# A change to a kernel

A Trainium2 kernel in Tile. Each change is traced through the code before it is run; then its result is given, and at the end why.

## The inputs

From the reference program:

~~~python
D_MODEL = 2048
BATCH = 1
SEQ = 1024
DEPTH = 1
N_MIXERS = 4
MIX_WIDTH = D_MODEL
RMS_EPS = 1e-6
NEG_INF = -1e30
S5_GROUP = 16
S5_GROUPS = MIX_WIDTH // S5_GROUP
S5_STATE = 64
S5_DT_MIN = 1e-3
S5_DT_MAX = 1e-1
DIFF_HEADS = 16
DIFF_HEAD_DIM = MIX_WIDTH // (2 * DIFF_HEADS)
Q_BLOCK = 128
MOBA_HEADS = 16
MOBA_HEAD_DIM = MIX_WIDTH // MOBA_HEADS
MOBA_BLOCK = 256
MOBA_TOPK = 3
MOBA_Q_CHUNK = 16
SWA_Q_HEADS = 32
SWA_KV_HEADS = 4
SWA_HEAD_DIM = MIX_WIDTH // SWA_Q_HEADS
SWA_WINDOW = 128
kernel_name = 'hybrid_s5_diff_moba_swa_trunk'
_drawn_inputs = setup_inputs
def setup_inputs(seed: int = 0) -> dict:
    key = jax.random.key(seed)
    ks = jax.random.split(key, 32)
    f32 = jnp.float32
    d, e = D_MODEL, MIX_WIDTH
    n_a, n_b, n_c, n_d = (_n_layers_of(0), _n_layers_of(1), _n_layers_of(2), _n_layers_of(3))
    g, p, c = S5_GROUPS, S5_STATE, S5_GROUP
    def nrm(k, shape, scale):
        return jax.random.normal(k, shape, f32) * scale
    swa_cols = SWA_Q_HEADS * SWA_HEAD_DIM + 2 * SWA_KV_HEADS * SWA_HEAD_DIM + e
    n_idx = jnp.arange(p, dtype=f32)
    return {
        'x': nrm(ks[0], (BATCH, SEQ, d), 1.0),
        'pre_norm': 1.0 + nrm(ks[1], (DEPTH, d), 0.02),
        'post_norm': 1.0 + nrm(ks[2], (DEPTH, d), 0.02),
        's5_w_in': nrm(ks[3], (n_a, d, 2 * e), d ** -0.5),
        's5_a_re': -0.5 + nrm(ks[4], (n_a, g, p), 0.01),
        's5_a_im': math.pi * n_idx + nrm(ks[5], (n_a, g, p), 0.01),
        's5_log_dt': jax.random.uniform(ks[6], (n_a, g), f32, math.log(S5_DT_MIN), math.log(S5_DT_MAX)),
        's5_b_re': nrm(ks[7], (n_a, g, p, c), (2 * c) ** -0.5),
        's5_b_im': nrm(ks[8], (n_a, g, p, c), (2 * c) ** -0.5),
        's5_c_re': nrm(ks[9], (n_a, g, c, p), 0.5),
        's5_c_im': nrm(ks[10], (n_a, g, c, p), 0.5),
        's5_d': nrm(ks[11], (n_a, e), 1.0),
        's5_w_glu': nrm(ks[12], (n_a, e, e), e ** -0.5),
        's5_b_glu': nrm(ks[13], (n_a, e), 0.01),
        's5_w_out': nrm(ks[14], (n_a, e, d), e ** -0.5),
        'diff_w_in': nrm(ks[15], (n_b, d, 4 * e), d ** -0.5),
        'diff_lq1': nrm(ks[16], (n_b, DIFF_HEAD_DIM), 0.1),
        'diff_lk1': nrm(ks[17], (n_b, DIFF_HEAD_DIM), 0.1),
        'diff_lq2': nrm(ks[18], (n_b, DIFF_HEAD_DIM), 0.1),
        'diff_lk2': nrm(ks[19], (n_b, DIFF_HEAD_DIM), 0.1),
        'diff_subln': 1.0 + nrm(ks[20], (n_b, 2 * DIFF_HEAD_DIM), 0.02),
        'diff_w_out': nrm(ks[21], (n_b, e, d), e ** -0.5),
        'moba_w_in': nrm(ks[22], (n_c, d, 4 * e), d ** -0.5),
        'moba_w_out': nrm(ks[23], (n_c, e, d), e ** -0.5),
        'swa_w_in': nrm(ks[24], (n_d, d, swa_cols), d ** -0.5),
        'swa_sinks': nrm(ks[25], (n_d, SWA_Q_HEADS), 0.5),
        'swa_w_out': nrm(ks[26], (n_d, e, d), e ** -0.5),
    }
def setup_inputs(seed=0):
    import zlib
    import numpy as np
    out = dict(_drawn_inputs(seed))
    spreads = {}
    factors = {'post_norm': 3.904, 's5_a_re': 8.0, 's5_b_glu': 8.0}
    for name, (base, spread) in spreads.items():
        noise = np.random.default_rng([zlib.crc32(name.encode()), seed]).standard_normal(out[name].shape)
        drawn = base * np.exp(spread * noise) if base else spread * noise
        out[name] = jnp.asarray(drawn.astype(out[name].dtype))
    for name, factor in factors.items():
        out[name] = (out[name] * factor).astype(out[name].dtype)
    return out
~~~

## The kernel

This version passes the check below. Parts that the changes do not touch are left out, as marked.

~~~python
import math
from collections import deque
from contextlib import ExitStack
import concourse.bass as bass
import concourse.tile as tile
from concourse import mybir
from concourse._compat import with_exitstack
F32 = mybir.dt.float32
F32R = mybir.dt.float32r
I32 = mybir.dt.int32
AF = mybir.ActivationFunctionType
OP = mybir.AluOpType
AX = mybir.AxisListType
EPS = 1e-6
NS = 8
NK = 128
GC = 16
# ... lines 18 to 33 left out
    op(v.tensor_scalar, r, n, -0.693359375, None, op0=OP.mult)
    op(v.tensor_tensor, r, r, xc, op=OP.add)
    op(v.tensor_scalar, p, n, 2.12194440e-4, None, op0=OP.mult)
    op(v.tensor_tensor, r, r, p, op=OP.add)
    _poly(op, v, p, r, [1.9875691500e-4, 1.3981999507e-3, 8.3334519073e-3, 4.1665795894e-2,
                        1.6666665459e-1, 5.0000001201e-1])
    op(v.tensor_tensor, p, p, r, op=OP.mult)
    op(v.tensor_tensor, p, p, r, op=OP.mult)
    op(v.tensor_tensor, p, p, r, op=OP.add)
    op(v.tensor_scalar, p, p, 1.0, None, op0=OP.add)
    op(v.tensor_scalar, e, n, 127.0, 2.0 ** 23, op0=OP.add, op1=OP.mult)
    op(v.tensor_tensor, out, p, e.bitcast(F32), op=OP.mult)
def _rsqrt(nc, pool, dst, var, tag, n=1, k=1.0, meanwhile=None):
    v = nc.vector
    r = pool.tile([128, n], F32, name=tag + "_r")
    t = pool.tile([128, n], F32, name=tag + "_t")
    nc.scalar.activation(r, var, AF.Sqrt)
    if meanwhile is not None:
        meanwhile()
    v.reciprocal(r, r)
    v.tensor_tensor(t, r, r, op=OP.mult)
    v.tensor_tensor(t, t, var, op=OP.mult)
    v.tensor_scalar(t, t, -0.5 * k, 1.5 * k, op0=OP.mult, op1=OP.add)
    v.tensor_tensor(dst, r, t, op=OP.mult)
@with_exitstack
def s5_trunk_kernel(ctx: ExitStack, tc: tile.TileContext, x, pre_norm, post_norm, w_in, a_re, a_im,
                    log_dt, b_re, b_im, c_re, c_im, d_skip, w_glu, b_glu, w_out, out):
    nc = tc.nc
    v, act, pe = nc.vector, nc.scalar, nc.tensor
    D = x.shape[2]
    KT = D // 128
    G = D // GC
    HB = G // 4
    E2 = 2 * D
    x, out = x[0], out[0]
    w_in, w_glu, w_out = w_in[0], w_glu[0], w_out[0]
    consts = ctx.enter_context(tc.tile_pool(name="consts", bufs=1))
    actp = ctx.enter_context(tc.tile_pool(name="acts", bufs=4 * KT))
    wp = ctx.enter_context(tc.tile_pool(name="weights", bufs=3))
    ev = ctx.enter_context(tc.tile_pool(name="evac", bufs=3))
    ps = ctx.enter_context(tc.tile_pool(name="psum", bufs=4, space=bass.MemoryType.PSUM))
    dram = ctx.enter_context(tc.tile_pool(name="scratch", bufs=1, space=bass.MemoryType.DRAM))
# ... lines 76 to 95 stand in the diff
                       ap=[[n, GC], [GC * n, 8], [1, 512]])
    def load_piece(i, ahead=False):
# ... lines 98 to 119 stand in the diff
            hv = h.rearrange("p (j c g) -> p j c g", j=4, c=GC)
            lv = l.rearrange("p (j c g) -> p j c g", j=4, c=GC)
        act.activation(hv, rv, AF.Copy)
        v.tensor_tensor(lv, rv, hv.bitcast(F32), op=OP.subtract)
        hi_t[i], lo_t[i] = h, l
    ident = consts.tile([128, 128], F32)
    kio = consts.tile([128, 128], F32)
    cmask = consts.tile([128, GC], F32)
    sgn = consts.tile([128, 1], F32)
    hpi = consts.tile([128, 1], F32)
    nc.gpsimd.iota(kio, pattern=[[1, 128]], base=0, channel_multiplier=-1,
                   allow_small_or_imprecise_dtypes=True)
    v.tensor_scalar(ident, kio, 0.0, None, op0=OP.is_equal)
    nc.gpsimd.iota(kio, pattern=[[1, 128]], base=0, channel_multiplier=0,
                   allow_small_or_imprecise_dtypes=True)
    v.tensor_tensor(cmask, ident[:, 0:16], ident[:, 32:48], op=OP.add)
    v.tensor_tensor(cmask, cmask, ident[:, 64:80], op=OP.add)
    v.tensor_tensor(cmask, cmask, ident[:, 96:112], op=OP.add)
    v.memset(sgn[0:64], 1.0)
    v.memset(sgn[64:128], -1.0)
    v.memset(hpi, math.pi / 2)
    gain = consts.tile([128, KT], F32)
    bhalf = consts.tile([128, KT], F32)
    dcol = consts.tile([128, HB], F32)
    tab2 = consts.tile([128, 3, G // 2], F32)
    tab_d = dram.tile([128, HB, 264], F32, name="tab_d")
    pw_d = dram.tile([8, G, 2, NP], F32, name="pw_d")
    bb_d = dram.tile([GC, G, 2, NP], F32, name="bb_d")
# ... lines 148 to 153 stand in the diff
    NQ = KT // 4
    p0 = ExitStack()
    keep = p0.enter_context(tc.tile_pool(name="keep", bufs=1))
    p0s = ExitStack()
    sm = p0s.enter_context(tc.tile_pool(name="small", bufs=1))
    ldt = sm.tile([G, 1], F32, name="ldt")
    lr = sm.tile([G, NP], F32, name="lr")
    li = sm.tile([G, NP], F32, name="li")
    gtmp = sm.tile([2 * KT, 128], F32, name="gtmp")
    dtmp = sm.tile([HB, 4, 32], F32, name="dtmp")
    rstd = sm.tile([128, NS], F32, name="rstd")
    var = sm.tile([128, NS], F32, name="var")
    ssq = sm.tile([128, NS, NQ], F32, name="ssq")
    act.activation(rstd[:, 0:1], hpi, AF.Sqrt)
    nc.gpsimd.dma_start(gtmp[:KT], pre_norm[0].rearrange("(k p) -> k p", p=128))
    nc.gpsimd.dma_start(gtmp[KT:], b_glu[0].rearrange("(k p) -> k p", p=128))
    v.memset(dtmp, 0.0)
    nc.gpsimd.dma_start(dtmp[:, :, :GC], d_skip[0].rearrange("(h j c) -> h j c", j=4, c=GC))
    hT = {}
    dg = {}
    xa = {}
    for s in range(4):
        for c in range(NQ):
            t = actp.tile([128, 512], F32, name="act")
            nc.sync.dma_start(t, xk[s][:, c * 512:(c + 1) * 512])
            xa[s, c] = t
    load_piece(0)
    for t, src in ((ldt, log_dt.rearrange("a g -> g a")), (lr, a_re[0]), (li, a_im[0])):
        nc.sync.dma_start(t, src)
    load_piece(1)
    load_piece(2)
    load_piece(3)
    for half in range(2):
        for kt in range(KT):
            hT[kt, half] = (actp.tile([128, 512], F32R, name="act"), actp.tile([128, 512], F32R, name="act"))
    p0x = ExitStack()
    xp = p0x.enter_context(tc.tile_pool(name="xload", bufs=4))
    def load_x(s):
        t = xp.tile([128, D], F32, name="x_t")
        nc.sync.dma_start(t, xk[s])
        for c in range(NQ):
            xa[s, c] = t[:, c * 512:(c + 1) * 512]
    sqa = ev.tile([128, 512], F32, name="ev_t", bufs=2)
    sqv = ev.tile([128, 512], F32, name="ev")
    dga = ev.tile([128, 512], F32, name="ev")
    def sq_x(s, c):
        if c % 2 == 0:
            act.activation(sqa, xa[s, c], AF.Square, accum_out=ssq[:, s, c:c + 1])
        else:
            v.scalar_tensor_tensor(sqv, xa[s, c], 1.0, xa[s, c], op0=OP.mult, op1=OP.mult,
                                   accum_out=ssq[:, s, c:c + 1])
    def rstd_x(s0, n):
        c = slice(s0, s0 + n)
        v.tensor_reduce(var[:, c], ssq[:, c], axis=AX.X, op=OP.add)
        v.tensor_scalar(var[:, c], var[:, c], 1.0 / D, EPS, op0=OP.mult, op1=OP.add)
        _rsqrt(nc, sm, rstd[:, c], var[:, c], "xr%d" % n, n)
# ... lines 210 to 212 left out
    def scale_x(s, c):
        if (s + c) % 2 == 0:
            act.activation(xa[s, c], xa[s, c], AF.Copy, scale=rstd[:, s:s + 1])
        else:
            v.tensor_scalar(xa[s, c], xa[s, c], rstd[:, s:s + 1], None, op0=OP.mult)
    def trans_x(half, kt, bk=None, js=(0, 1, 2, 3)):
        if kt >= KT:
            return
        pb = bank("s") if bk is None else bk
        c, o = divmod(kt * 128, 512)
        for j in js:
            po, xi = pb[:, j * 128:(j + 1) * 128], xa[4 * half + j, c][:, o:o + 128]
            if half == 0:
# ... lines 226 to 228 left out
        if js[-1] < 3:
            return pb
        h, l = hT[kt, half]
        act.activation(h, pb, AF.Copy, scale=gain[:, kt:kt + 1])
        v.scalar_tensor_tensor(l, pb, gain[:, kt:kt + 1], h.bitcast(F32), op0=OP.mult, op1=OP.subtract)
    ops = deque()
    def chain(lst):
        def op(f, *a, **k):
            lst.append(lambda: f(*a, **k))
        return op
    gp = nc.gpsimd
    def small(name):
        return sm.tile([G, NP], F32, name=name)
    def merge(a, b):
        while a or b:
            for q in (a, b):
                if q:
                    ops.append(q.popleft())
    op = chain(ops)
    den, t4 = small("den"), small("t4")
    op(gp.tensor_tensor, den, lr, lr, op=OP.mult)
    op(gp.tensor_tensor, t4, li, li, op=OP.mult)
    op(gp.tensor_tensor, den, den, t4, op=OP.add)
# ... lines 252 to 254 left out
    op(gp.tensor_scalar, th, li, dt, None, op0=OP.mult)
    op(gp.tensor_scalar, lrdt, lr, dt, None, op0=OP.mult)
    qa, qb = deque(), deque()
# ... lines 258 to 263 left out
    op(gp.tensor_tensor, r_, r_, th, op=OP.add)
    for c in (-4.837512969970703125e-4, -7.54978995489188e-8):
        op(gp.tensor_scalar, z_, n_, c, None, op0=OP.mult)
        op(gp.tensor_tensor, r_, r_, z_, op=OP.add)
    op(gp.tensor_tensor, z_, r_, r_, op=OP.mult)
    sn, cs = small("sn"), keep.tile([G, NP], F32, name="cs")
    _poly(op, gp, sn, z_, [-1.9515295891e-4, 8.3321608736e-3, -1.6666654611e-1])
    op(gp.tensor_tensor, sn, sn, z_, op=OP.mult)
    op(gp.tensor_tensor, sn, sn, r_, op=OP.mult)
    op(gp.tensor_tensor, sn, sn, r_, op=OP.add)
# ... lines 274 to 276 left out
    op(gp.tensor_tensor, cs, cs, z_, op=OP.mult)
    op(gp.tensor_scalar, cs, cs, -0.5, None, op0=OP.add)
    op(gp.tensor_tensor, cs, cs, z_, op=OP.mult)
    op(gp.tensor_scalar, cs, cs, 1.0, None, op0=OP.add)
    op = chain(qb)
    m_, am, cq, sq_ = small("m_"), small("am"), small("cq"), keep.tile([G, NP], F32, name="sq_")
    op(gp.tensor_scalar, m_, n_, 0.25, MAGIC, op0=OP.mult, op1=OP.add)
    op(gp.tensor_scalar, m_, m_, -MAGIC, None, op0=OP.add)
    op(gp.tensor_scalar, m_, m_, -4.0, None, op0=OP.mult)
    op(gp.tensor_tensor, m_, m_, n_, op=OP.add)
    op(gp.tensor_scalar, am, m_, 0.0, 2.0, op0=OP.is_gt, op1=OP.mult)
    op(gp.tensor_scalar, am, am, -1.0, None, op0=OP.add)
    op(gp.tensor_tensor, am, am, m_, op=OP.mult)
    op(gp.tensor_scalar, cq, am, -1.0, 1.0, op0=OP.mult, op1=OP.add)
    op(gp.tensor_scalar, sq_, am, -1.0, 2.0, op0=OP.mult, op1=OP.add)
    op(gp.tensor_tensor, sq_, sq_, m_, op=OP.mult)
# ... lines 293 to 303 left out
    op(gp.tensor_tensor, ta[:, 0], ta[:, 0], tb[:, 0], op=OP.subtract)
# ... lines 305 to 310 left out
    op(gp.tensor_tensor, t3, am1, lr, op=OP.mult)
    op(gp.tensor_tensor, t4, ab_i, li, op=OP.mult)
    op(gp.tensor_tensor, t3, t3, t4, op=OP.add)
    op(gp.tensor_tensor, t4, am1, li, op=OP.mult)
    op(gp.tensor_tensor, fr, t3, den, op=OP.mult)
    op(gp.tensor_tensor, t3, ab_i, lr, op=OP.mult)
    op(gp.tensor_tensor, t3, t3, t4, op=OP.subtract)
    op(gp.tensor_tensor, fi, t3, den, op=OP.mult)
    ch = keep.tile([G, 3, NP], F32, name="ch")
    tau = sn
    op(gp.tensor_tensor, am, mag, mag, op=OP.mult)
    op(gp.tensor_scalar, tau, r_, 4.0 / math.pi, None, op0=OP.mult)
    op(gp.tensor_tensor, am, am, am, op=OP.mult)
    op(gp.tensor_scalar, m_, tau, MAGIC, -MAGIC, op0=OP.add, op1=OP.add)
    op(gp.tensor_tensor, ch[:, 0], am, am, op=OP.mult)
    op(gp.tensor_tensor, tau, tau, m_, op=OP.subtract)
    op(gp.tensor_scalar, ch[:, 1], tau, 96.0, -96.0, op0=OP.add, op1=OP.add)
    op(gp.tensor_tensor, ch[:, 2], tau, ch[:, 1], op=OP.subtract)
# ... lines 329 to 331 left out
    for lo_, n in ((1, 1), (2, 2), (4, 4)):
        sa = slice(1, 1 + n)
        so = slice(1 + lo_, 1 + lo_ + n)
# ... lines 335 to 338 left out
        op(gp.tensor_tensor, pr[:, so], ta[:, :n], tb[:, :n], op=OP.subtract)
# ... lines 340 to 343 left out
    def params(n):
        for _ in range(n):
            if ops:
                ops.popleft()()
# ... lines 348 to 354 left out
    def vec_rest():
        pb = bank("s")
        pe.transpose(pb[:, :2 * KT], bperm, ident[:2 * KT, :2 * KT])
        v.tensor_scalar(bhalf, pb[:, KT:2 * KT], 0.5, None, op0=OP.mult)
# ... lines 359 to 362 left out
    def prep():
        while not x_done:
            yield
        p0x.close()
        p0s.close()
        p1 = ExitStack()
        big = p1.enter_context(tc.tile_pool(name="prep", bufs=1))
        craw = big.tile([G, GC, 2, NP], F32, name="tabA")
        brw = big.tile([G, 2, NP, GC], F32, name="tabB")
# ... lines 372 to 386 left out
        for f, p in enumerate((pr, pi)):
            po = pst[:, :, f].rearrange("p h g t -> p t h g")
            for t0 in range(0, 9, 4):
# ... lines 390 to 394 left out
                act.activation(po[:NP, t0:t0 + nt], pv, AF.Copy)
# ... lines 396 to 398 left out
        def transposed(src, st, scale):
            o = st.rearrange("p h g c -> p c h g")
            for c0 in range(0, GC, 4):
                pb = bank("s")
                for j in range(4):
                    pe.transpose(pb[:, j * G:(j + 1) * G], src(c0 + j), ident[:G, :G])
                pv = pb[:, :4 * G].rearrange("p (c h g) -> p c h g", c=4, g=4)
                act.activation(o[:, c0:c0 + 4], pv, AF.Copy, scale=scale)
                yield pv, slice(c0, c0 + 4)
        for _ in range(YA):
            yield
        st = big.tile([128, HB, 2, 4, GC], F32, name="st12")
# ... lines 411 to 416 left out
        bb = big.tile([G, GC, 2, NP], F32, name="tabA")
# ... lines 418 to 420 left out
        for c0 in (0, 8):
            sl = slice(c0, c0 + 8)
            for o, a, b, op in ((0, 0, 1, OP.subtract), (1, 1, 0, OP.add)):
                t1 = ev.tile([128, 512], F32, name="ev_t", bufs=2).rearrange("g (c p) -> g c p", c=8)[:G]
                t2 = ev.tile([128, 512], F32, name="ev").rearrange("g (c p) -> g c p", c=8)[:G]
# ... lines 426 to 431 left out
        st = big.tile([128, HB, 4, GC], F32, name="st3")
        for _ in range(YB):
            yield
        for _ in transposed(lambda c: bb[:, c].rearrange("g a p -> g (a p)"), st, 1.0):
            yield
        nc.gpsimd.dma_start(tab_d[:, :, 128:192], st.rearrange("p h g c -> p h (g c)"))
        zpad = ev.tile([128, 128], F32, name="ev_t", bufs=2)
# ... lines 439 to 441 left out
        p1.close()
        p0.close()
        yield
    s5s = ExitStack()
    s5 = None
    S_b = []
    def s5_begin():
        nonlocal s5
        s5 = s5s.enter_context(tc.tile_pool(name="s5", bufs=1))
        t = s5.tile([128, 4, NK], F32, name="S")
        v.memset(t, 0.0)
        S_b.append(t)
    C0 = math.sqrt(2.0 / math.pi)
    rot = [128, 2, 2, NK]
    def s5_steps(h):
        st = {}
        blk, o = divmod(h, 2)
        def tab():
            st["t"] = s5.tile([128, 264], F32, name="tab", bufs=2)
            nc.sync.dma_start(st["t"], tab_d[:, h])
        def tab_in():
# ... lines 463 to 466 left out
            nc.sync.dma_start(st["P"].rearrange("p g f n -> p (g f n)"),
                              bass.AP(tensor=a.tensor, offset=a.offset, ap=[[n, 8], [0, GC], [1, 512]]))
            a = bb_d[0, 4 * h]
            nc.sync.dma_start(st["B"].rearrange("p g f n -> p (g f n)"),
                              bass.AP(tensor=a.tensor, offset=a.offset, ap=[[0, 8], [n, GC], [1, 512]]))
        def out_coef(part):
            t = st["t"]
            def cf(i):
                return t[:, 192 + 36 * i:228 + 36 * i].rearrange("p (g t) -> p g t", g=4)[:, :, :, None] \
                    .to_broadcast([128, 4, 9, GC])
            def fld(f):
                return t[:, 64 * f:64 * f + 64].rearrange("p (g c) -> p g c", g=4)[:, :, None, :] \
                    .to_broadcast([128, 4, 9, GC])
            if part == 0:
                st["Q"] = s5.tile([128, 4, 9, GC], F32, name="Q", bufs=2)
                v.tensor_tensor(st["Q"], cf(0), fld(0), op=OP.mult)
            elif part == 1:
                st["tmp"] = s5.tile([128, 4, 9, GC], F32, name="otmp")
# ... lines 485 to 487 left out
        def in_coef(part):
# ... lines 489 to 493 left out
            elif part == 1:
                st["wb"] = s5.tile(shp, F32, name="rotsb")
                v.tensor_tensor(st["wb"], P[:, :, 1:2].to_broadcast(shp), B, op=OP.mult)
            else:
                W = st["W1"] = s5.tile([128, 4, 2, NP], F32, name="W1", bufs=2)
                v.tensor_tensor(W[:, :, 0], st["wa"][:, :, 0], st["wb"][:, :, 1], op=OP.subtract)
                v.tensor_tensor(W[:, :, 1], st["wa"][:, :, 1], st["wb"][:, :, 0], op=OP.add)
        def phase(i):
# ... lines 502 to 505 left out
            if i < 2:
# ... lines 507 to 510 left out
                v.scalar_tensor_tensor(w[:, i], kio, f1, m[:, i], op0=OP.mult, op1=OP.subtract)
# ... lines 512 to 515 left out
        def sincos():
            w, m = st["w"], st["m"]
            c = s5.tile([128, 2, NK], F32, name="cos", bufs=2)
            s = s5.tile([128, 2, NK], F32, name="sin", bufs=2)
            act.activation(w, w, AF.Abs)
            act.activation(m, m, AF.Abs)
            act.activation(c, w, AF.Sin, bias=hpi, scale=-2.0 * math.pi)
            act.activation(s, m, AF.Sin, bias=hpi, scale=-2.0 * math.pi)
# ... lines 524 to 531 left out
        def evac():
            hs = st["hs"] = s5.tile([128, 128], F32, name="H")
            act.activation(hs[:, GC:], st["Hp"][:, GC:128], AF.Copy)
            v.scalar_tensor_tensor(hs[:, :GC], cmask, dcol[:, h:h + 1], st["Hp"][:, :GC], op0=OP.mult, op1=OP.add)
            hp = hp_d[h % NHP]
            nc.gpsimd.dma_start(hp[:, 1], hs)
            t = st["T"] = s5.tile([128, 4, 128], F32, name="T", bufs=2)
            for g in range(4):
                a = hp[32 * g:32 * g + GC].rearrange("c a b -> c (a b)")
                nc.gpsimd.dma_start(t[:, g], bass.AP(tensor=a.tensor, offset=a.offset + 16,
                                                     ap=[[16, 8], [256, 16], [1, 128]]))
        def load_u():
            st["U"] = s5.tile([128, 4, NK], F32, name="U", bufs=2)
# ... lines 545 to 554 left out
        def times(src, which):
            st["A" if which == "cb" else "B"] = s5.tile(rot, F32, name="rot" + which)
            v.tensor_tensor(st["A" if which == "cb" else "B"], st[src], st[which], op=OP.mult)
        def unrot():
            V = st["V"] = s5.tile(rot, F32, name="rotV")
            v.tensor_tensor(V[:, 0], st["A"][:, 0], st["B"][:, 1], op=OP.add)
            v.tensor_tensor(V[:, 1], st["A"][:, 1], st["B"][:, 0], op=OP.subtract)
        def scan():
            X = st["X"] = s5.tile(rot, F32, name="rotX")
            for i in range(2):
                r8 = tab2[:, 0, 2 * h + i:2 * h + i + 1].to_broadcast([128, NK])
                for hh in range(2):
                    v.tensor_tensor_scan(X[:, hh, i], r8, st["V"][:, hh, i], 0.0, op0=OP.mult, op1=OP.add)
        def state(par):
            S = S_b[0].rearrange("p (i a) k -> p a i k", a=2)
            n = NK - 1
            sl = slice(64 * par, 64 * par + 64)
            A, B = st["A"], st["B"]
            v.tensor_tensor(S[0:64, par, :, 1:], A[sl, 0, :, :n], B[sl, 1, :, :n], op=OP.subtract)
            v.tensor_tensor(S[64:128, par, :, 1:], A[sl, 1, :, :n], B[sl, 0, :, :n], op=OP.add)
# ... lines 575 to 581 left out
        def gelu(i):
            y = st["y"]
            if i == 0:
                t = st["gt"] = s5.tile([128, 512], F32, name="gel_t")
                act.activation(t, y, AF.Square)
                act.activation(t, t, AF.Copy, scale=C0 * 0.044715, bias=C0)
            elif i == 1:
                v.tensor_tensor(st["gt"], st["gt"], y, op=OP.mult)
            elif i == 2:
                act.activation(st["gt"], st["gt"], AF.Tanh)
            else:
                g = s5.tile([128, 512], F32, name="gel_g", bufs=2)
                v.scalar_tensor_tensor(g, st["gt"], 1.0, y, op0=OP.add, op1=OP.mult)
                nc.gpsimd.dma_start(g_d[blk].rearrange("s c g k -> (s c) g k")[:, 4 * o:4 * o + 4],
                                    g.rearrange("p (g k) -> p g k", g=4))
        return [(0, tab, ()), (1, tab_in, ()), (8, in_coef, (0,)), (9, in_coef, (1,)), (10, in_coef, (2,)),
                (12, phase, (0,)), (13, phase, (1,)), (14, phase, (2,)),
                (15, out_coef, (0,)), (16, out_coef, (1,)), (17, out_coef, (2,)), (18, sincos, ()),
                (22, build, ()), (26, evac, ()), (34, load_u, ()), (44, chunk_in, ()),
                (48, times, ("pv", "cb")), (49, times, ("pv", "sb")), (50, unrot, ()), (51, scan, ()),
                (52, times, ("X", "cb")), (53, times, ("X", "sb")), (54, state, (0,)), (55, state, (1,)),
                (62, output, ()), (65, gelu, (0,)), (67, gelu, (1,)), (68, gelu, (2,)), (70, gelu, (3,))]
    TICK = 26
    thunks = {}
    def at(slot, f, *a):
        thunks.setdefault(slot, []).append((f, a))
    def plan(start):
        at(start, s5_begin)
        for h in range(HB):
            for off, f, a in s5_steps(h):
                at(start + TICK * h + off, f, *a)
    slot = [0]
    bg = [prep()]
    def advance(n):
        for _ in range(n):
            if bg[0] is not None and slot[0] >= BG0:
                if next(bg[0], 0) == 0:
                    bg[0] = None
                    plan(slot[0] + 14)
            for f, a in thunks.pop(slot[0], []):
                f(*a)
            slot[0] += 1
    def flush():
        while bg[0] is not None or thunks:
            advance(1)
    BG0, YA, YB = KT, 6, 7
    PI = [0]
    LA, SA = 4, 2
    def begin_piece():
        i = PI[0]
        PI[0] += 1
        load_piece(i + LA)
# ... lines 634 to 650 stand in the diff
        if t < KT:
            o = ev.tile([128, 4, NK], F32, name="ev")
            act.activation(o[:, ::-1], p.rearrange("p (s k) -> p s k", s=4), AF.Copy)
            dst = u_d[t].rearrange("s c g k -> (c g) s k")[:, 4 * (1 - h):4 * (1 - h) + 4]
            nc.sync.dma_start(dst, o)
        elif i == 0:
            w = evw[h] = ev.tile([128, 512], F32, name="ev_t", bufs=2)
            act.activation(w, p, AF.Tanh, scale=0.5)
        else:
            o = ev.tile([128, 512], F32, name="ev")
            v.scalar_tensor_tensor(o, evw[h], 1.0, p, op0=OP.add, op1=OP.mult)
            (nc.sync if t < 2 * KT - 2 else nc.gpsimd).dma_start(z_d[t - KT][h], o)
    for s in range(2):
        for c in range(NQ):
            sq_x(s, c)
    rstd_x(0, 2)
    diag_x(0)
    diag_x(1)
    vec_gain()
    NE = min(7, KT)
    pp0 = {0: bank("d")}
    first = [trans_x(0, k, None if k < 4 else bank("d"), (0, 1)) for k in range(NE)]
    for s in (2, 3):
        for c in range(NQ):
            sq_x(s, c)
        rstd_x(s, 1)
        diag_x(s)
        if s == 3:
            split_piece(0)
        for k in range(NE):
            trans_x(0, k, first[k], (s,))
    split_piece(1)
    v.tensor_copy(bperm.rearrange("k (c g) -> k c g", c=GC), gtmp.rearrange("k (g c) -> k c g", c=GC))
    hooks = {}
    def hook(ui, kt, f, *a):
        hooks.setdefault((ui, kt), []).append((f, a))
    for i in range(4 * NQ):
        hook(0, i * KT // (4 * NQ), sq_x, 4 + i // NQ, i % NQ)
    params(3)
    hook(0, 4, inv_den)
    hook(0, 4, params, len(ops))
    hook(1, 2, vec_rest)
    hook(1, 0, rstd_x, 4, 4)
    for i in range(4 * NQ):
        hook(1, 1 + i * 5 * KT // (8 * 4 * NQ), scale_x, 4 + i % 4, i // 4)
    for k in range(4):
        hook(1, KT - 4 + k, trans_x, 1, k)
    xload = {0: (4,), 1: (5,), 2: (6,), 3: (7,)} if KT == 16 else {0: (4, 5, 6, 7)}
    for ui, (t, halves) in enumerate(units):
        pp = {h: bank("d") for h in halves} if ui else pp0
        lastz = ui == len(units) - 1
        for k0 in range(0, KT, 4):
            i = PI[0]
            wh, wl = begin_piece()
            for s in xload.get(i, ()):
                load_x(s)
            for j in range(4):
                kt = k0 + j
                js = slice(j * 128, (j + 1) * 128)
                tg = [(pp[h], hT[kt, h][0], hT[kt, h][1]) for h in halves]
                for o, xh, xl in tg:
                    pe.matmul(o, lhsT=wh[:, js], rhs=xh, start=kt == 0, stop=False)
                for o, xh, xl in tg:
                    pe.matmul(o, lhsT=wh[:, js], rhs=xl, start=False, stop=False)
                for o, xh, xl in tg:
                    pe.matmul(o, lhsT=wl[:, js], rhs=xh, start=False, stop=kt == KT - 1)
                if ui == 0:
                    trans_x(0, kt + NE)
                if ui == 2:
                    trans_x(1, kt + 4)
                for f, a in hooks.get((ui, kt), ()):
                    f(*a)
                if ui == 2 and kt == KT - 1:
                    x_done.append(1)
                advance(len(halves))
                for _ in range(len(halves)):
# ... lines 727 to 733 stand in the diff
        if KT < 16 or lastz:
            while pending:
                evac_unit(*pending.popleft()[1])
        if ui == len(units) - 2:
# ... lines 738 to 900 stand in the diff
    import numpy as np
    import concourse.bacc as bacc
    from concourse.bass_utils import run_bass_kernel_spmd
    nc = bacc.Bacc("TRN2", target_bir_lowering=False, num_devices=1)
    arrays, args = {}, []
    for name in _INS:
        a = np.ascontiguousarray(inputs[name])
        arrays[f"in_{name}_dram"] = a
        args.append(nc.dram_tensor(f"in_{name}_dram", a.shape, mybir.dt.from_np(a.dtype), kind="ExternalInput").ap())
    shape = tuple(inputs['x'].shape)
    args.append(nc.dram_tensor("out_0_dram", shape, F32, kind="ExternalOutput").ap())
    with tile.TileContext(nc) as tc:
        s5_trunk_kernel(tc, *args)
    r = run_bass_kernel_spmd(nc, [arrays], core_ids=[0])
    return r.results[0]["out_0_dram"]
~~~

## The check

Each version is built for the chip and then run in the instruction-level simulator with its race detector on. The run must end, and the outputs must be finite and agree with the reference within bounds. A version can fail by a data race, a semaphore race, a deadlock, NaN or inf, wrong values, a read of memory that it has not written, or a refusal by the build. The simulator fills memory that was never written with NaN and refuses most reads of bytes that still belong to an earlier tile. Tile gives a tile its slot at its first write; tiles of one tag take their slots in the order in which the code first writes them, while other ready work may be reordered; a deadlock over slots is found when the kernel is built.

## Change 1, to the kernel above

~~~diff
--- before.py
+++ after.py
@@ -76,20 +76,27 @@
     ctx.enter_context(tc.manual_schedule())
     def bank(tag):
         return ps.tile([128, 512], F32, tag=tag, name="ps_" + tag)
+    assert KT == 16
+    KH = KT // 2
+    TERMS = {1: ((0, 0), (1, 1), OP.add), 2: ((0, 0),), 3: ((0, 1), (1, 1), OP.subtract),
+             4: ((1, 0), (0, 0), OP.subtract), 5: ((1, 1),), 6: ((0, 0), (0, 1), OP.add),
+             7: ((1, 0), (1, 1), OP.add)}
+    PRODUCTS = (3, 6, 1, 5, 2, 4, 7)
     pieces = []
     units = [(0, (0,)), (1, (0,)), (0, (1,)), (1, (1,))] + [(t, (0, 1)) for t in range(2, 2 * KT)]
     for t, _ in units:
         for k0 in range(0, KT, 4):
             pieces.append(("in", t, k0))
-    for half in range(2):
-        for n in range(D // 512):
-            for kt in range(KT):
-                pieces.append(("glu", n, kt))
-        for n in range(D // 512):
-            for kt in range(KT):
-                pieces.append(("out", n, kt))
-    last = len(pieces) - KT
+    for n in range(KT // 2):
+        for k0 in range(0, KT, 2):
+            pieces.append(("glu", n, k0))
+    for m in PRODUCTS:
+        for nb in range(2):
+            for kt in range(KH):
+                pieces.append(("out", m, (nb, kt)))
+    last = len(pieces) - KH
     raw_t, hi_t, lo_t = {}, {}, {}
+    late = {}
     def rows_cg(w, kt, c0):
         n = w.shape[1]
         return bass.AP(tensor=w.tensor, offset=w.offset + kt * 128 * n + c0,
@@ -98,22 +105,34 @@
         if i >= len(pieces) or i >= last and not ahead:
             return
         kind, a, b = pieces[i]
-        r = wp.tile([128, 512], F32, name="w_raw", bufs=4) if i < last else ev.tile([128, 512], F32, name="ev")
-        raw_t[i] = r
+        if kind == "out":
+            nb, kt = b
+            raw_t[i] = []
+            for j, (kh, nh) in enumerate(TERMS[a][:2]):
+                r = (wp if j == 0 else late["wq"]).tile([128, 512], F32, name="w_raw" if j == 0 else "w_rb", bufs=4)
+                nc.sync.dma_start(r, rows_cg(w_out, KH * kh + kt, 1024 * nh + 512 * nb))
+                raw_t[i].append(r)
+            return
+        r = wp.tile([128, 512], F32, name="w_raw", bufs=4)
+        raw_t[i] = [r]
         if kind == "in":
             src = w_in[b * 128:(b + 4) * 128, a * 128:(a + 1) * 128].rearrange("(k p) n -> p k n", p=128)
             nc.sync.dma_start(r.rearrange("p (k n) -> p k n", k=4), src)
         else:
-            nc.sync.dma_start(r, rows_cg(w_glu if kind == "glu" else w_out, b, a * 512))
+            src = w_glu[b * 128:(b + 2) * 128, a * 256:(a + 1) * 256].rearrange("(k p) n -> p k n", p=128)
+            nc.sync.dma_start(r.rearrange("p (k n) -> p k n", k=2), src)
     def split_piece(i):
         if i >= len(pieces) or i not in raw_t:
             return
-        r = raw_t.pop(i)
+        r, *more = raw_t.pop(i)
+        kind, a, _ = pieces[i]
+        if more:
+            nc.gpsimd.tensor_tensor(r, r, more[0], op=TERMS[a][2])
         if i >= last:
             h, l = actp.tile([128, 512], F32R, name="act"), actp.tile([128, 512], F32R, name="act")
         else:
             h, l = wp.tile([128, 512], F32R, name="w_hi"), wp.tile([128, 512], F32R, name="w_lo")
-        if pieces[i][0] == "out":
+        if kind == "out":
             rv, hv, lv = r, h, l
         else:
             rv = r.rearrange("p (j g c) -> p j c g", j=4, c=GC)
@@ -148,6 +167,8 @@
     u_d = [dram.tile([NS, GC, 8, NK], F32, name=f"u_d{t}") for t in range(KT)]
     g_d = [dram.tile([NS, GC, 8, NK], F32, name=f"g_d{t}") for t in range(KT)]
     z_d = [dram.tile([2, 128, 512], F32, name=f"z_d{t}") for t in range(KT)]
+    y_d = [[dram.tile([128, 512], F32, name=f"y_d{h}_{k}") for k in range(KH)] for h in range(2)]
+    s_d = {m: [dram.tile([128, 512], F32, name=f"s_d{m}_{k}") for k in range(KH)] for m in (1, 2, 4, 5, 6, 7)}
     NHP = 3
     hp_d = [dram.tile([128, 2, 128], F32, name=f"hp_d{i}") for i in range(NHP)]
     xk = x.rearrange("(k s) d -> s k d", s=NS)
@@ -634,17 +655,26 @@
         split_piece(i + SA)
         return hi_t.pop(i), lo_t.pop(i)
     gact = {}
-    def load_g(half, kt, pool=ev):
-        r = pool.tile([128, 512], F32, name="ev")
-        q = nc.sync if half == 0 else nc.gpsimd
-        q.dma_start(r.rearrange("p (s k) -> p s k", s=4),
-                    g_d[kt].rearrange("s c g k -> (c g) s k")[:, 4 * half:4 * half + 4])
-        return r
-    def split_g(half, kt, r):
-        h, l = actp.tile([128, 512], F32R, name="act"), actp.tile([128, 512], F32R, name="act")
+    to_fetch = deque((kt, half) for kt in range(KT) for half in range(2))
+    fetched = deque()
+    def fetch_g():
+        if to_fetch:
+            kt, half = to_fetch.popleft()
+            r = act2.tile([128, 512], F32, name="act2")
+            nc.sync.dma_start(r.rearrange("p (s k) -> p s k", s=4),
+                              g_d[kt].rearrange("s c g k -> (c g) s k")[:, 4 * half:4 * half + 4])
+            fetched.append((kt, half, r))
+    def split(r, pool=None, name="act"):
+        pool = pool or actp
+        h, l = pool.tile([128, 512], F32R, name=name), pool.tile([128, 512], F32R, name=name)
         act.activation(h, r, AF.Copy)
         v.tensor_tensor(l, r, h.bitcast(F32), op=OP.subtract)
-        gact[kt, half] = (h, l)
+        return h, l
+    def next_g():
+        if fetched:
+            kt, half, r = fetched.popleft()
+            gact[kt, half] = split(r)
+            fetch_g()
     pending = deque()
     evw = {}
     def evac_unit(t, h, p, i):
@@ -727,7 +757,7 @@
                     if pending and pending[0][0] <= slot[0]:
                         evac_unit(*pending.popleft()[1])
                 if lastz:
-                    split_g(0, kt, graw[kt])
+                    next_g()
         for i in range(1 if t < KT else 2):
             for h in pp:
                 pending.append((slot[0] + 4 + 2 * i, (t, h, pp[h], i)))
@@ -738,163 +768,246 @@
             flush()
             s5s.close()
             fin = ctx.enter_context(tc.tile_pool(name="fin", bufs=1))
-            pgain = fin.tile([128, D], F32, name="pgain")
-            nc.gpsimd.dma_start(pgain, bass.AP(tensor=post_norm.tensor, offset=post_norm.offset, ap=[[0, 128], [1, D]]))
-            gp = ExitStack()
-            gpool = gp.enter_context(tc.tile_pool(name="graw", bufs=KT))
-            graw = [load_g(0, kt, gpool) for kt in range(KT)]
-    gp.close()
-    NC = D // 512
+            act2 = ctx.enter_context(tc.tile_pool(name="act2", bufs=KT))
+            late["wq"] = ctx.enter_context(tc.tile_pool(name="wq", bufs=4))
+            for _ in range(KT):
+                fetch_g()
     ok = out.rearrange("(k s) d -> s k d", s=NS)
     front, back = deque(), deque()
     groups = [0]
-    def step(kt):
-        if front:
-            front.popleft()()
-        elif back:
+    def step():
+        for _ in range(2 if len(front) > 4 else 1):
+            if front:
+                front.popleft()()
+        if back:
             back.popleft()()
-    def ahead(n, load, use):
+    def ahead(n, load, use, lag=2):
         got = {}
         def item(i):
             if i < n:
                 got[i] = load(i)
-            if i >= 2:
-                use(i - 2, got.pop(i - 2))
-        for i in range(n + 2):
+            if i >= lag:
+                use(i - lag, got.pop(i - lag))
+        for i in range(n + lag):
             back.append(lambda i=i: item(i))
     def banks():
         groups[0] += 1
         return [bank("ds"[groups[0] % 2]) for _ in range(4)]
-    def load_z(half, m, zt):
-        zt[m] = fin.tile([128, 512], F32, name="zl", bufs=2)
-        nc.gpsimd.dma_start(zt[m], z_d[m][half])
-    def glu_evac(half, m, p, yact, zt):
-        st = []
-        def gate():
-            z = zt[m]
-            q = ev.tile([128, 512], F32, name="ev_t", bufs=2)
-            st.append(q)
+    def store(dst, t):
+        nc.gpsimd.dma_start(dst, t)
+    def fetch(src):
+        r = ev.tile([128, 512], F32, name="ev")
+        nc.sync.dma_start(r, src)
+        return r
+    S = {3: {}}
+    def glu_evac(m, pp):
+        k = m % KH
+        st = {}
+        def gate(h):
+            z = fin.tile([128, 512], F32, name="zl", bufs=2)
+            nc.gpsimd.dma_start(z, z_d[m][h])
+            q = st[h] = ev.tile([128, 512], F32, name="ev_t", bufs=2)
+            act.activation(q, pp[h], AF.Tanh, scale=0.25, bias=bhalf[:, m:m + 1])
+            st["z"] = z
+        def mix(h):
+            q, z = st[h], st["z"]
             f = fin.tile([128, 512], F32, name="gf")
-            act.activation(q, p, AF.Tanh, scale=0.25, bias=bhalf[:, m:m + 1])
-            gh, gl = gact[m, half]
+            gh, gl = gact[m, h]
             v.tensor_tensor(f, gh.bitcast(F32), gl.bitcast(F32), op=OP.add)
             v.scalar_tensor_tensor(q, q, 1.0, z, op0=OP.add, op1=OP.mult)
-            if m % 4 < 2:
-                load_z(half, m + 2, zt)
             v.tensor_tensor(q, q, f, op=OP.mult)
-        def split():
-            q = st[0]
-            h, l = actp.tile([128, 512], F32R, name="act"), actp.tile([128, 512], F32R, name="act")
-            act.activation(h, q, AF.Copy)
-            v.tensor_tensor(l, q, h.bitcast(F32), op=OP.subtract)
-            yact[m] = (h, l)
-        return [gate, split]
-    def out_evac(n, s, p, Y, ysum):
-        cs_ = slice(n * 512, (n + 1) * 512)
+            if m < KH and h == 0:
+                S[3][k] = split(q, act2, "act2")
+        def first():
+            store(y_d[0][k], st[0])
+            store(y_d[1][k], st[1])
+            v.tensor_tensor(st[0], st[1], st[0], op=OP.subtract)
+        def first_out():
+            store(s_d[6][k], st[0])
+        def recall():
+            st["r"] = [fetch(y_d[h][k]) for h in range(2)]
+        def second():
+            store(s_d[4][k], st[1])
+            r0, r1 = st["r"]
+            t = st["t"] = ev.tile([128, 512], F32, name="ev")
+            v.tensor_tensor(t, r0, st[1], op=OP.add)
+            v.tensor_tensor(r0, r0, st[0], op=OP.add)
+            v.tensor_tensor(r1, r1, st[1], op=OP.add)
+            v.tensor_tensor(st[0], st[0], st[1], op=OP.subtract)
+        def second_out():
+            store(s_d[1][k], st["t"])
+            store(s_d[5][k], st["r"][0])
+            store(s_d[2][k], st["r"][1])
+            store(s_d[7][k], st[0])
+        steps = [lambda: gate(0), lambda: mix(0), lambda: gate(1), lambda: mix(1)]
+        return steps + ([first, first_out] if m < KH else [recall, second, second_out])
+    for n in range(KT // 2):
+        pp = banks()
+        for k0 in range(0, KT, 2):
+            wh, wl = begin_piece()
+            for i in range(2):
+                kt = k0 + i
+                for j in range(2):
+                    js = slice((2 * i + j) * 128, (2 * i + j + 1) * 128)
+                    tg = [(pp[2 * j + half], *gact[kt, half]) for half in range(2)]
+                    for o, gh, gl in tg:
+                        pe.matmul(o, lhsT=wh[:, js], rhs=gh, start=kt == 0, stop=False)
+                    for o, gh, gl in tg:
+                        pe.matmul(o, lhsT=wh[:, js], rhs=gl, start=False, stop=False)
+                    for o, gh, gl in tg:
+                        pe.matmul(o, lhsT=wl[:, js], rhs=gh, start=False, stop=kt == KT - 1)
+                for _ in range(2):
+                    next_g()
+                step()
+        for j in range(2):
+            front.extend(glu_evac(2 * n + j, pp[2 * j:2 * j + 2]))
+    Y = {}
+    ysum = [fin.tile([128, 4, 4], F32, name=f"ysum{h}") for h in range(2)]
+    yr = [fin.tile([128, 4], F32, name=f"yr{h}") for h in range(2)]
+    pgain = []
+    def y_tile(h, s, n):
+        if (h, s, n) not in Y:
+            Y[h, s, n] = actp.tile([128, 512], F32, name="act")
+        return Y[h, s, n]
+    def final(h, s, n):
         j = ev.tile([128, 512], F32, name="ev_t", bufs=2)
-        act.activation(j, p, AF.Square, accum_out=ysum[:, s, n:n + 1])
-        v.tensor_tensor(Y[:, s, cs_], p, pgain[:, cs_], op=OP.mult)
-    def out_scale(ysum, yr):
+        act.activation(j, Y[h, s, n], AF.Square, accum_out=ysum[h][:, s, n:n + 1])
+        gained.append((h, s, n))
+    gained = deque()
+    def gain_next():
+        if gained and pgain:
+            h, s, n = gained.popleft()
+            nc.gpsimd.tensor_tensor(Y[h, s, n], Y[h, s, n], pgain[n], op=OP.mult)
+    def out_evac(m, nb, s, p):
+        lo, hi = nb, 2 + nb
+        if m == 3:
+            act.activation(y_tile(0, s, hi), p, AF.Copy)
+        elif m == 6:
+            v.tensor_tensor(y_tile(1, s, hi), p, Y[0, s, hi], op=OP.add)
+        elif m == 1:
+            act.activation(y_tile(0, s, lo), p, AF.Copy)
+            v.tensor_tensor(Y[1, s, hi], p, Y[1, s, hi], op=OP.add)
+        elif m == 5:
+            v.tensor_tensor(Y[0, s, lo], Y[0, s, lo], p, op=OP.subtract)
+            v.tensor_tensor(Y[0, s, hi], p, Y[0, s, hi], op=OP.add)
+            final(0, s, hi)
+        elif m == 2:
+            act.activation(y_tile(1, s, lo), p, AF.Copy)
+            v.tensor_tensor(Y[1, s, hi], Y[1, s, hi], p, op=OP.subtract)
+            final(1, s, hi)
+        elif m == 4:
+            v.tensor_tensor(Y[0, s, lo], p, Y[0, s, lo], op=OP.add)
+            v.tensor_tensor(Y[1, s, lo], p, Y[1, s, lo], op=OP.add)
+            final(1, s, lo)
+        else:
+            v.tensor_tensor(Y[0, s, lo], p, Y[0, s, lo], op=OP.add)
+            final(0, s, lo)
+    def out_scale(h):
         yv = fin.tile([128, 4], F32, name="yv")
-        v.tensor_reduce(yv, ysum, axis=AX.X, op=OP.add)
+        v.tensor_reduce(yv, ysum[h], axis=AX.X, op=OP.add)
         v.tensor_scalar(yv, yv, 1.0 / (64.0 * D), EPS, op0=OP.mult, op1=OP.add)
-        _rsqrt(nc, fin, yr, yv, "yr", 4, 0.125)
-    def last_part(s, ysum):
-        yv = fin.tile([128, 1], F32, name="yp", bufs=2)
-        v.tensor_reduce(yv, ysum[:, s, :NC - 1], axis=AX.X, op=OP.add)
-        v.tensor_scalar(yv, yv, 1.0 / (64.0 * D), EPS, op0=OP.mult, op1=OP.add)
-        return yv
-    def last_scale(n, s, p, Y, ysum, yr, yv):
-        j = ev.tile([128, 512], F32, name="ev_t", bufs=2)
-        act.activation(j, p, AF.Square, accum_out=ysum[:, s, n:n + 1])
-        v.scalar_tensor_tensor(yv, ysum[:, s, n:n + 1], 1.0 / (64.0 * D), yv, op0=OP.mult, op1=OP.add)
-        cs_ = slice(n * 512, (n + 1) * 512)
-        _rsqrt(nc, fin, yr[:, s:s + 1], yv, "yl", 1, 0.125,
-               lambda: v.tensor_tensor(Y[:, s, cs_], p, pgain[:, cs_], op=OP.mult))
-    def out_x(half, s, n):
-        xr = ev.tile([128, 512], F32, name="ev") if n % 2 or half == 0 else fin.tile([128, 512], F32, name="zl", bufs=2)
-        (nc.gpsimd if half == 0 else nc.sync).dma_start(xr, xk[4 * half + s][:, n * 512:(n + 1) * 512])
+        _rsqrt(nc, fin, yr[h], yv, "yr", 4, 0.125)
+    def out_x(h, s, n, pool):
+        xr = ev.tile([128, 512], F32, name="ev") if pool is ev else pool.tile([128, 512], F32, name="act")
+        nc.sync.dma_start(xr, xk[4 * h + s][:, n * 512:(n + 1) * 512])
         return xr
-    def out_final(half, s, n, Y, yr, xr):
-        cs_ = slice(n * 512, (n + 1) * 512)
-        v.scalar_tensor_tensor(Y[:, s, cs_], Y[:, s, cs_], yr[:, s:s + 1], xr, op0=OP.mult, op1=OP.add)
-        (nc.gpsimd if half == 0 else act).dma_start(ok[4 * half + s][:, cs_], Y[:, s, cs_])
-    for half in range(2):
-        yact = {}
-        for n in range(NC):
+    def out_add(h, s, n, xr):
+        v.scalar_tensor_tensor(Y[h, s, n], Y[h, s, n], yr[h][:, s:s + 1], xr, op0=OP.mult, op1=OP.add)
+    def out_store(h, s, n, q):
+        q.dma_start(ok[4 * h + s][:, n * 512:(n + 1) * 512], Y[h, s, n])
+    def load_gain():
+        for n in range(4):
+            g = actp.tile([128, 512], F32, name="act")
+            nc.gpsimd.dma_start(g, bass.AP(tensor=post_norm.tensor, offset=post_norm.offset + 512 * n,
+                                           ap=[[0, 128], [1, 512]]))
+            pgain.append(g)
+    def second_half(i, xr):
+        s, n = i // 4, i % 4
+        while any(g[0] == 1 and g[1] == s for g in gained):
+            gain_next()
+        out_add(1, s, n, xr)
+        if i > 0:
+            out_store(1, (i - 1) // 4, (i - 1) % 4, nc.gpsimd)
+    xs = {}
+    for q, m in enumerate(PRODUCTS):
+        if q + 1 < len(PRODUCTS):
+            nm = PRODUCTS[q + 1]
+            S[nm] = {}
+            def get(kt, nm=nm):
+                pool, name = (act2, "act2") if nm in (5, 7) else (actp, "act")
+                h, l = pool.tile([128, 512], F32R, name=name), pool.tile([128, 512], F32R, name=name)
+                nc.sync.dma_start(l.bitcast(F32), s_d[nm][kt])
+                return h, l
+            def use(kt, hl, nm=nm):
+                h, l = hl
+                act.activation(h, l.bitcast(F32), AF.Copy)
+                v.tensor_tensor(l, l.bitcast(F32), h.bitcast(F32), op=OP.subtract)
+                S[nm][kt] = hl
+            ahead(KH, get, use)
+        if m == 4:
+            load_gain()
+        if m == 7:
+            front.append(lambda: out_scale(1))
+            ahead(16, lambda i: out_x(1, i // 4, i % 4, ev), second_half)
+            back.append(lambda: out_store(1, 3, 3, nc.gpsimd))
+        for nb in range(2):
             pp = banks()
-            zt = {}
-            for kt in range(KT):
+            if m == 7 and nb == 1:
+                break
+            for kt in range(KH):
                 wh, wl = begin_piece()
-                gh, gl = gact[kt, half]
-                for j in range(4):
-                    js = slice(j * 128, (j + 1) * 128)
-                    pe.matmul(pp[j], lhsT=wh[:, js], rhs=gh, start=kt == 0, stop=False)
-                    pe.matmul(pp[j], lhsT=wh[:, js], rhs=gl, start=False, stop=False)
-                    pe.matmul(pp[j], lhsT=wl[:, js], rhs=gh, start=False, stop=kt == KT - 1)
-                step(kt)
-                if kt >= KT - 2:
-                    load_z(half, 4 * n + kt - (KT - 2), zt)
-            for j in range(4):
-                front.extend(glu_evac(half, 4 * n + j, pp[j], yact, zt))
-        if KT < 8:
-            while front:
-                front.popleft()()
-        if half == 0:
-            ahead(KT, lambda kt: load_g(1, kt), lambda kt, r: split_g(1, kt, r))
-        ysum = fin.tile([128, 4, NC], F32, name="ysum", bufs=2)
-        yr = fin.tile([128, 4], F32, name="yr", bufs=2)
-        if half == 0:
-            finY = ctx.enter_context(tc.tile_pool(name="finY", bufs=1))
-        Y = finY.tile([128, 4, D], F32, name="Y")
-        for n in range(NC):
-            pp = banks()
-            if half == 1 and n == NC - 1:
-                break
-            for kt in range(KT):
-                wh, wl = begin_piece()
-                yh, yl = yact[kt]
-                if half == 1 and n == NC - 2:
+                yh, yl = S[m][kt]
+                if m == 7:
                     load_piece(last + kt, True)
                     split_piece(last + kt - 2)
                 for s in range(4):
                     ss = slice(s * 128, (s + 1) * 128)
                     pe.matmul(pp[s], lhsT=yh[:, ss], rhs=wh, start=kt == 0, stop=False)
                     pe.matmul(pp[s], lhsT=yh[:, ss], rhs=wl, start=False, stop=False)
-                    pe.matmul(pp[s], lhsT=yl[:, ss], rhs=wh, start=False, stop=kt == KT - 1)
-                step(kt)
+                    pe.matmul(pp[s], lhsT=yl[:, ss], rhs=wh, start=False, stop=kt == KH - 1)
+                step()
+                if m == 4 or m == 7:
+                    gain_next()
             for s in range(4):
-                front.append(lambda n=n, s=s, p=pp[s], Y=Y, ys=ysum: out_evac(n, s, p, Y, ys))
-        if half == 0:
-            back.append(lambda ys=ysum, yr=yr: out_scale(ys, yr))
-            ahead(4 * NC, lambda i: out_x(0, i // NC, i % NC),
-                  lambda i, xr, Y=Y, yr=yr: out_final(0, i // NC, i % NC, Y, yr, xr))
-    n = NC - 1
+                front.append(lambda m=m, nb=nb, s=s, p=pp[s]: out_evac(m, nb, s, p))
     ws = []
     for s in range(4):
         ss = slice(s * 128, (s + 1) * 128)
-        xr = {}
-        for kt in range(KT):
+        for n in range(4):
+            xs[n] = out_x(0, s, n, actp)
+        for kt in range(KH):
             if s == 0:
-                if NC == 1:
-                    load_piece(last + kt, True)
-                split_piece(last + kt + min(2, KT - 1 - kt) if NC > 1 else last + kt)
+                split_piece(last + kt + min(2, KH - 1 - kt))
                 ws.append((hi_t.pop(last + kt), lo_t.pop(last + kt)))
             wh, wl = ws[kt]
-            yh, yl = yact[kt]
+            yh, yl = S[7][kt]
             pe.matmul(pp[s], lhsT=yh[:, ss], rhs=wh, start=kt == 0, stop=False)
             pe.matmul(pp[s], lhsT=yh[:, ss], rhs=wl, start=False, stop=False)
-            pe.matmul(pp[s], lhsT=yl[:, ss], rhs=wh, start=False, stop=kt == KT - 1)
-            step(kt)
-            if kt == KT // 2:
-                while front:
-                    front.popleft()()
-                for c in range(NC):
-                    xr[c] = out_x(1, s, c)
-                yv = last_part(s, ysum)
-        last_scale(n, s, pp[s], Y, ysum, yr, yv)
-        for c in range(NC):
-            out_final(1, s, c, Y, yr, xr[c])
+            pe.matmul(pp[s], lhsT=yl[:, ss], rhs=wh, start=False, stop=kt == KH - 1)
+            step()
+            gain_next()
+        if s == 0:
+            while front:
+                front.popleft()()
+        while any(g[0] == 0 and g[1] == s for g in gained):
+            gain_next()
+        yv = fin.tile([128, 1], F32, name="yp", bufs=2)
+        y1 = fin.tile([128, 1], F32, name="yq", bufs=2)
+        v.tensor_tensor(yv, ysum[0][:, s, 0:1], ysum[0][:, s, 2:3], op=OP.add)
+        v.tensor_tensor(yv, yv, ysum[0][:, s, 3:4], op=OP.add)
+        v.tensor_scalar(yv, yv, 1.0 / (64.0 * D), EPS, op0=OP.mult, op1=OP.add)
+        Ys = Y[0, s, 1]
+        v.tensor_tensor(Ys, pp[s], Ys, op=OP.add)
+        j = ev.tile([128, 512], F32, name="ev_t", bufs=2)
+        act.activation(j, Ys, AF.Square, accum_out=y1)
+        v.scalar_tensor_tensor(yv, y1, 1.0 / (64.0 * D), yv, op0=OP.mult, op1=OP.add)
+        _rsqrt(nc, fin, yr[0][:, s:s + 1], yv, "yl", 1, 0.125,
+               lambda: v.tensor_tensor(Ys, Ys, pgain[1], op=OP.mult))
+        for n in (0, 2, 3, 1):
+            out_add(0, s, n, xs[n])
+            out_store(0, s, n, act)
+    while back:
+        back.popleft()()
 _INS = ['x', 'pre_norm', 'post_norm', 's5_w_in', 's5_a_re', 's5_a_im', 's5_log_dt', 's5_b_re', 's5_b_im',
         's5_c_re', 's5_c_im', 's5_d', 's5_w_glu', 's5_b_glu', 's5_w_out']
 def kernel(**inputs):
~~~

### Trace

1. Hunks in order.
   - Top: `pieces` becomes 8×8 `glu` pieces of two k-tiles by 256 columns, then 7×2×8 `out` pieces. `last = len(pieces) - KH`. `TERMS`, `PRODUCTS` and `late` are new.
   - `load_piece`: tag `w_raw` (4) plus `w_rb` (4, pool `wq`). `out` loads use `rows_cg`; `glu` loads use a plain `(k p) n -> p k n`.
   - `split_piece`: a gpsimd add/subtract of two raw tiles, then the split into `w_hi`/`w_lo`, or `act` from `last` on.
   - DRAM tiles `y_d`, `s_d`.
   - `fetch_g`/`split`/`next_g`: g through tag `act2` (16) into `act`.
   - Last z unit: `next_g()` per kt.
   - Tail: pools `fin`, `act2`, `wq`; new `step`, `ahead` with `lag`, `glu_evac`, `out_evac`, `second_half`, the product loop, and the last output block.

2. Algebra of the seven products. With A00, A10 in `st[0]`, `st[1]` for m<8 and A01, A11 for m>=8:
   - `s_d[6]`=A10−A00, `s_d[4]`=A11, `s_d[1]`=A00+A11, `s_d[5]`=A00+A01, `s_d[2]`=A10+A11, `s_d[7]`=A01−A11, and `S[3]`=A00.
   - The weights are B01−B11 for 3, B00+B01 for 6, B00+B11 for 1, B11 for 5, B00 for 2, B10−B00 for 4, B10+B11 for 7.
   - `out_evac` forms C01=M3+M5, C11=M6+M3+M1−M2, C10=M2+M4, C00=M1−M5+M4+M7. These are Strassen's formulas, and M6 reads `Y[0, s, hi]` while it still holds M3 alone.

3. SBUF in bytes per partition.
   - `actp` 64×2048=131072, `wp` 10×2048=20480, `ev` 5×2048=10240, `act2` 32768, `wq` 8192, `zl`+`gf` 6144. Sum 208896.
   - The removed `pgain` 8192 and `Y` 32768 equal the added `wq` and `act2`, so the large tiles total the same 208896 as before. The small `fin` tiles grow only by `yq`, about 64 bytes with padding.
   - The printed consts come to about 2176, and `bperm`, whose allocation is not printed, may add 512. With about 480 of small `fin` tiles the total is about 212064, against 229376−16384, about 208 KiB. It fits by the Trainium skill's SBUF size table, narrowly.

4. g slots. 16 tiles are fetched at first. The last z unit splits 16 of them (kt 0..7, both halves) and fetches 16 more. In glu n=0, two `next_g` calls per kt finish all 32 by kt=7, before `gact[8, half]` is read. `act` frees 4 slots per kt in the last unit and takes 2, then reaches 64 exactly. `act2` then takes the 8 pairs of `S[3]`, after the raw g tiles are gone.

5. `act` during the products. The count at m=2 is at most S2 16 + S4 16 + Y 32 = 64. At m=4 it is S4 16 + Y 32 + gain 4 = 52. At m=7 it is Y 32 + 4 + last weights 16 + xs 4 = 56. No excess.

6. PSUM groups. glu n=7 is group 8 on tag `d`; product 3 nb=1 is group 10, also `d`. Its front of 14 items pops 2,2,2,2,2,1,1,1 = 13 in eight steps, which includes both gates of m=15. The banks are read before reuse.

7. `w_raw` in product 7, nb 0. At kt=2, pieces last−4, last−3, last, last+1 are live when last−2 is loaded: a fifth tile for four slots. Can this lock? The slot is freed by the split of last−4, which runs on gpsimd, ACT and DVE. It needs a `w_hi`/`w_lo` pair released by earlier matmuls and nothing from the blocked load. The same holds for the load of last+2 (freed by the split of last), and at kt=3. No cycle.

8. `glu` weight rows. `fetch_g` reads `g_d[kt].rearrange("s c g k -> (c g) s k")`, so partition 8c+g holds feature 16g+c of the block. The old load used `rows_cg`, whose `ap=[[n, GC], [GC * n, 8], ...]` puts row c+16g on partition 8c+g.
   - The new load is `w_glu[b * 128:(b + 2) * 128, ...].rearrange("(k p) n -> p k n", p=128)`, so partition p holds row p.
   - `split_piece` permutes only columns, by `"p (j g c) -> p j c g"`.
   - Example: partition 1 holds g feature 16 (c=0, g=1) but weight row 1. The contraction pairs the wrong features, so every gate preactivation is wrong though finite. This is a certain value error.

9. The start of product 7: who writes `yr[1]` before `second_half` reads it? The only writer is `out_scale(1)`, through `_rsqrt(nc, fin, yr[h], ...)`.
   - In m=4 nb=1 the front starts with 4 items and empties in 8 steps, then four `out_evac` items are appended. At m=7 `front.append(lambda: out_scale(1))` makes five: e0, e1, e2, e3, scale.
   - `back` held 10 items from the load of S7 over 16 steps, so it is empty. It now receives `ahead(16, ..., second_half)` with lag 2.

10. By hand, with `step` popping front (two if more than 4) and then `if back:`:
    - step at kt=0: len 5, e0 and e1 run; back item 0 loads x 0.
    - step at kt=1: e2; item 1 loads x 1.
    - step at kt=2: e3; item 2 loads x 2 and calls `use(0)`, which is `second_half(0, xr)`.
    - step at kt=3: `out_scale(1)`.

    So `out_add(1, 0, 0, xr)` is emitted at kt=2 and reads `yr[1][:, 0:1]`, one step before its first write.

11. Could something else order or fill it? `yr` is a list of two tiles made once. The `while any(...)` loop in `second_half` runs only gain multiplies. Nothing memsets `yr[1]`. The old `step` popped `back` only in an `elif` when the front was empty, which gave the ordering; that guard is gone. Tile derives dependencies from the order in which code is emitted, so the later write becomes a write after this read, not its producer. The read meets bytes that were never written.

12. The last block. `split_piece` reaches last+7 at kt=5, before its pop at kt=7. `ysum[0]` columns 0, 2, 3 are written once the front is emptied, and column 1 is replaced by `y1`. The remaining `back` items drain over 32 more steps. Nothing further here.

13. Weighing. Two faults stand, both independent of schedule: the unpermuted `w_glu` rows, which show only when outputs are compared, and the read of `yr[1]` before any write, which is met while the kernel is built or run. The second comes first. Expected: a refused read of unwritten memory at the first `out_add` of half 1. Should that read go undetected, NaN or wrong values would follow.

Verdict before the run: it reads memory that it has not written, or goes out of bounds (chance of passing: 3 in 100).

### Result

The version read memory that it had not written, or went out of bounds.

~~~text
RuntimeError: Attempt to read data for sbuf tensor yr1_10874 (id: 1825) accessed memory that's potentially conflicting with
  - bb_7693 (line 486, id: 1322)
~~~

## Trying a fix

Step 10 found it: `yr1_10874` is `yr[1]`, read by `out_add(1, 0, 0, xr)` before `out_scale(1)` wrote it; `bb_7693` is the earlier `bb` tile on its bytes. The scale must be emitted before any `second_half` item. Step 8's `w_glu` row order is mended too.

~~~diff
--- before.py
+++ after.py
@@ -98,8 +98,8 @@
     raw_t, hi_t, lo_t = {}, {}, {}
     late = {}
-    def rows_cg(w, kt, c0):
+    def rows_cg(w, kt, c0, cols=512):
         n = w.shape[1]
         return bass.AP(tensor=w.tensor, offset=w.offset + kt * 128 * n + c0,
-                       ap=[[n, GC], [GC * n, 8], [1, 512]])
+                       ap=[[n, GC], [GC * n, 8], [1, cols]])
     def load_piece(i, ahead=False):
         if i >= len(pieces) or i >= last and not ahead:
@@ -120,6 +120,6 @@
             nc.sync.dma_start(r.rearrange("p (k n) -> p k n", k=4), src)
         else:
-            src = w_glu[b * 128:(b + 2) * 128, a * 256:(a + 1) * 256].rearrange("(k p) n -> p k n", p=128)
-            nc.sync.dma_start(r.rearrange("p (k n) -> p k n", k=2), src)
+            for k in range(2):
+                nc.sync.dma_start(r[:, k * 256:(k + 1) * 256], rows_cg(w_glu, b + k, a * 256, 256))
     def split_piece(i):
         if i >= len(pieces) or i not in raw_t:
@@ -948,5 +948,7 @@
             load_gain()
         if m == 7:
-            front.append(lambda: out_scale(1))
+            while front:
+                front.popleft()()
+            out_scale(1)
             ahead(16, lambda i: out_x(1, i // 4, i % 4, ev), second_half)
             back.append(lambda: out_store(1, 3, 3, nc.gpsimd))
~~~

Draining `front` emits the four evacuations of m=4, nb=1, which complete `ysum[1]`, and then the scale; only afterwards is `second_half` queued. No tile is added and `ahead` keeps lag 2, so the three `ev` slots still suffice. The two 256-column loads put row c+16g on partition 8c+g, as g is laid out. The remaining risks are the fifth live `w_raw` tile in product 7 and a value fault that the refused read hid; neither looks likely. Chance of passing: 77 in 100.

The patched version passed the check.

The run confirms that the patched version builds, ends and agrees with the reference; it was not run on a chip. The patch cures the read of `yr[1]`. It gives up the interleaving of product 4's last four evacuations with product 7's first steps. Draining `front` inside `second_half` at i == 0 would be another place (not run). The row repair was not run alone, so no run proves that hunk by itself. The `bb_7693` of the message is not clearly the variable `bb` of `prep`, whose tile is named `tabA`: by the offsets of the diff, line 486 of the changed file falls among the left-out lines of `tab_in`. The cause does not depend on which earlier tile it is.

## Why change 1 failed

A producer queued in one list is ordered before a consumer queued in another only if the popping rule makes it so. This comes from the code: `step` now pops `back` on each call, whatever `front` still holds.

Before the change two things protected these lines. `out_scale` went into `back` ahead of the `out_final` items, and the `elif` kept both behind the evacuations in `front`.

The code settles the chip question: on a chip `Y[1, 0, 0]` would be scaled by leftover bytes, giving wrong output (not run).

The trace in hindsight. The forecast before the first run was right, and by the real cause: step 10 decided it, and its pop counts recount correctly.

Step 11 has two statements to correct. "The read meets bytes that were never written": the message gives them as possibly those of an earlier tile. "The old `step` popped `back` only in an `elif`", "which gave the ordering": the old `elif` kept `back` behind `front`, but the place of `out_scale` ahead of the `out_final` items in `back` put the scale before its readers. The patched version keeps the new `step`.

Step 8's unpermuted `w_glu` rows are absent from the patched version, which loads each k-tile with `rows_cg(w_glu, b + k, a * 256, 256)`. Their wrong values were not run. The passing run settles the space doubt of step 3, partly an estimate because `bperm` is not printed, and the slot doubt of step 7.

To carry over. When a change moves a producer into another work queue than its consumers, or lets one step pop both queues, run the pops by hand and check that the producer is emitted before the first consumer.
